# A change to a kernel

A Trainium2 kernel in raw Bass. Each change is traced through the code before it is run; then its result is given, and at the end why.

## The inputs

From the reference program:

~~~python
D_MODEL = 1024
BATCH = 1
SEQ = 512
DEPTH = 1
CHUNK = 64
Q_BLOCK = 128
MLA_HEADS = 8
MLA_NOPE = 64
MLA_ROPE = 32
MLA_QK = MLA_NOPE + MLA_ROPE
MLA_V = 64
Q_LORA = 256
KV_LORA = 128
ROPE_BASE = 10000.0
CA_HEADS = 8
CA_HEAD_DIM = 64
LEFT_CHUNKS = 8
BAND = (LEFT_CHUNKS + 1) * CHUNK
MAX_REL = 256
MLA_WIDTH = MLA_HEADS * MLA_V
CA_WIDTH = CA_HEADS * CA_HEAD_DIM
IN_WIDTHS = (Q_LORA, KV_LORA, MLA_ROPE, CA_WIDTH, CA_WIDTH, CA_WIDTH, D_MODEL, D_MODEL)
IN_WIDTH = Q_LORA + KV_LORA + MLA_ROPE + 3 * CA_WIDTH + 2 * D_MODEL
N_GROUPS = 4
EXPERTS_PER_GROUP = 8
N_EXPERTS = N_GROUPS * EXPERTS_PER_GROUP
TOP_K = 2
EXPERT_FF = 256
NORM_EPS = 1e-6
NEG_INF = -1e30
N_MOD = 6
D_MIX = 2 * D_MODEL
D_ATT = D_MIX // 2
ATT_HEAD_DIM = 64
ATT_HEADS = D_ATT // ATT_HEAD_DIM
ATT_STEPS = 128
DILATIONS = (1, 4, 16)
D_SSM = D_MIX - D_ATT
SSM_HEAD_DIM = 64
SSM_HEADS = D_SSM // SSM_HEAD_DIM
SSM_GROUPS = 2
SSM_STATE = 128
CONV_WIDTH = 4
CHUNK_2 = 128
NORM_EPS_2 = 1e-5
def setup_inputs(seed=0):
    out = dict(first_inputs(seed))
    for name, value in second_inputs(seed + 1).items():
        if name != "x":
            out[name + "_2"] = value
    return out
def setup_inputs(seed=0):
    import zlib
    import numpy as np
    out = dict(_drawn_inputs(seed))
    spreads = {}
    factors = {'g_mix': 3.245,
     'g_q': 8.0,
     'g_kv': 3.425,
     'b_re': 11.138,
     'conv_b_2': 3.549,
     'ln_b_2': 2.675,
     'b_rg': 5.2,
     'g_ffn': 2.872}
    for name, (base, spread) in spreads.items():
        noise = np.random.default_rng([zlib.crc32(name.encode()), seed]).standard_normal(out[name].shape)
        drawn = base * np.exp(spread * noise) if base else spread * noise
        out[name] = __import__('jax').numpy.asarray(drawn.astype(out[name].dtype))
    for name, factor in factors.items():
        out[name] = (out[name] * factor).astype(out[name].dtype)
    return out
~~~

## The kernel

This version passes the check below. Parts that the changes do not touch are left out, as marked.

~~~python
from contextlib import ExitStack
import numpy as np
import concourse.bass as bass
from concourse import mybir
F32 = mybir.dt.float32
F32R = mybir.dt.float32r
I32 = mybir.dt.int32
ALU = mybir.AluOpType
ACT = mybir.ActivationFunctionType
AX_X = mybir.AxisListType.X
P = 128
T = 512
TT = T // P
D = 1024
KT = D // P
# ... lines 16 to 39 left out
V_NAMES = [("c", 8), ("b_ada", 48), ("g_mix", 8), ("g_ffn", 8), ("g_final", 8), ("g_q", 2), ("g_kv", 1),
           ("conv_w", 48), ("conv_b", 12), ("att_g", 8), ("ssm_g", 8), ("ln_g", 8), ("ln_b", 8),
# ... lines 42 to 53 left out
def build(nc, xT_d, vec_d, rows_d, pos_d, rel_d, wr_d, wdt_d, pre_d, moe_d, post_d, out_d):
    ctx = ExitStack()
    with ctx:
# ... lines 57 to 67 left out
        RC, RCr = region("RC", [P, KT, T])
        RD, RDr = region("RD", [P, KT, T])
# ... lines 70 to 78 left out
        RINV = sb("RINV", [P, T])
        MASK = sb("MASK", [P, T])
        ident = sb("ident", [P, P])
        ones = sb("ones", [P, P])
        upper = sb("upper", [P, P])
        vec = sb("vec", [P, NV])
        rows = sb("rows", [P, NR])
        small = sb("small", [P, 256])
        w_r = sb("w_r", [P, KT, 64])
        wdt = w_r[:, :, 36:52]
        iota64 = sb("iota64", [P, SLOTS])
        nqi = sb("nqi", [1, 1], I32)
        units = sb("units", [1, 2, SLOTS], I32)
        cpad = sb("cpad", [P, KT, 32 + ADA_WIDE - 1])
        ps = [ctx.enter_context(nc.psum_tensor(f"ps{i}", [P, T], F32)) for i in range(8)]
        ext_d = nc.dram_tensor("ext_scratch", [HG, 640], F32, kind="Internal").ap()
        exp_d = nc.dram_tensor("expert_rows", [ZERO_ROW + P, D], F32, kind="Internal").ap()
        mod = small[:, 8:56]
        A1 = small[:, 56:64]
        A2 = small[:, 64:72]
        gt1h = small[:, 72:80]
        rowsum = small[:, 80:96]
        rsinv = small[:, 96:112]
        eps1 = small[:, 112:113]
        eps2 = small[:, 113:114]
        cnt = small[:, 114:118]
        rcol = small[:, 114:118]
        aneg = small[:, 120:136]
        tok_w = small[:, 144:152].rearrange("p (j t) -> p j t", j=2)
        tok_row = small[:, 152:160].bitcast(I32)
        slot_w = small[:, 160:162]
        strip_sum = small[:, 180:196]
        half_sum = small[:, 196:232]
        rinv_c = small[:, 232:236]
        late_w = small[:, 164:180].rearrange("p (t e) -> p t e", t=TT)
        ada_rows = [RF[:, 4, :], RF[:, 5, :], RC[:, 4, :]]
        def ada_cols(g, at):
            n = len(ADA_GROUPS[g])
            return at[:, 0:4 * n].rearrange("p (b j) -> p j b", j=n)
        def ada_mods(g, at):
            return at.rearrange("p (j b) -> p j b", b=4)
        def nmax(n, s):
            i = 140 + n % 2 * 2 + s
            return small[:, i:i + 1]
        def sums(n, s):
            i = n // 4 % 2 * 8 + T_ORDER[n % 4] * 2 + s
            return rowsum[:, i:i + 1]
        def pair_sums(tile, pair):
            return tile[:, pair % 2 * 8:pair % 2 * 8 + 8]
        def probs(n):
            return (SB, PB)[n % 2]
        def turned_probs(n):
            return (PTB, OTK)[n % 2]
        TURNED = (0, 1, 2)
# ... lines 133 to 138 stand in the diff
        cosT, sinT = PB[:, 0, :], PB[:, 1, :]
        qlT, kvT, krT = RH[:, 0:2, :], RH[:, 2, :], RH[:, 3, :]
        qnT, kvnT = RH[:, 4:6, :], RH[:, 6, :]
        qbT, kbT = RC[:, 0:4, :], RC[:, 4:8, :]
        vb, va = RF[:, 0:4, :], RF[:, 4:8, :]
        oaT, obT = RH[:, 0:4, :], RH[:, 4:8, :]
        RBf = RB[:, :, :].rearrange("p a b -> p (a b)")
        RCf = RC[:, :, :].rearrange("p a b -> p (a b)")
        w_r_in = RCf[:, 0:288].rearrange("p (k n) -> p k n", k=KT)
        wdt_in = RCf[:, 288:416].rearrange("p (k n) -> p k n", k=KT)
        REf = RE[:, :, :].rearrange("p a b -> p (a b)")
        RFf = RF[:, :, :].rearrange("p a b -> p (a b)")
        RDf = RD[:, :, :].rearrange("p a b -> p (a b)")
        RHf = RH[:, :, :].rearrange("p a b -> p (a b)")
        RGf = RG[:, :, :].rearrange("p a b -> p (a b)")
        h2_hi, h2_lo = (r.rearrange("p (t a) c -> p t (a c)", t=TT) for r in (RCr, RGr))
        h2_raw = RGf.rearrange("p (t d) -> p t d", t=TT)
        posm = RBf[:, 0:(MAXPASS * N_EXP + 1) * TT]
        sg = RBf[:, 1040:1552].rearrange("p (a x) -> p a x", a=2)
        hid = MASK[:, :].rearrange("p (a f) -> p a f", a=2)
        hidT = RINV[:, :].rearrange("p (a f s) -> p a f s", a=2, f=2)
        pos0 = RBf[:, 1552:1552 + N_EXP * TT].rearrange("p (t e) -> p t e", t=TT)
        OHr = RDr[:, 0:4, :].rearrange("p (a b) (c s) -> p a (b c) s", a=2, c=2)
        slots_by_token = RDr[:, 0:2, :]
        late_z = RHr[:, :, :].rearrange("p (u s x) c -> p u s (x c)", u=2, s=2)
        Z = RDf[:, 2048:4096].rearrange("p (a d) -> p a d", a=2)
        Xg = RHf.rearrange("p (a k s) -> p a k s", a=2, k=KT)
        Xu = SB[:, 1, :].rearrange("p (k s) -> p k s", k=KT)
        OHu = RBr[:, :, :].rearrange("p a b -> p (a b)")[:, 1680:1680 + TT * SLOTS].rearrange("p (t s) -> p t s", t=TT)
        top_rows = [r.rearrange("p (t d) -> p t d", t=TT) for r in (RCf, RGf)]
        moe_homes = [r[:, a:a + 4, :].rearrange("p a b -> p (a b)") for r in (RE, RF) for a in (0, 4)]
        moe_homes += [ring[:, a:a + 2, :].rearrange("p a d -> p (a d)") for a in (8, 0, 10, 2, 4, 6)]
        moe_homes += [PQ[:, :, :].rearrange("p a c -> p (a c)"), RBf[:, 2048:4096]]
        earlier = OTK[:, 0, 256:256 + (TT - 1) * N_EXP].rearrange("p (t e) -> p t e", t=TT - 1)
        chosen = OTK[:, 0, 0:TT * N_EXP].rearrange("p (t e) -> p t e", t=TT)
        xg_tok = RHf.rearrange("p (t h c) -> p t h c", t=TT, h=SSM_H)
        d_col = small[:, 240:248]
        decay = REf[:, 0:2048].rearrange("p (h l) -> p h l", h=SSM_H)
        xgd = REf[:, 2048:3072].rearrange("p (h c) -> p h c", h=SSM_H)
        y_off = REf[:, 3072:4096].rearrange("p (h c) -> p h c", h=SSM_H)
        convbuf = [REf[:, 0:T + 3], REf[:, 1024:1024 + T + 3]]
        b_tok = RFf[:, 2048:3072].rearrange("p (g t n) -> p g t n", g=2, t=TT)
        state = RFf[:, 3072:4096].rearrange("p (g x) -> p g x", g=2)
        dt_t, cs_t, tot_t, adt_t, sd_t, dte_t, dec_t, tmp_t = (
            MASK[:, i * 64:(i + 1) * 64].rearrange("p (t h) -> p t h", t=TT) for i in range(8))
        cs_rows = w_r[:, :, :].rearrange("p k n -> p (k n)")[:, 0:P]
        adt_all = MASK[:, 192:256]
        cbm = OTK[:, :, :].rearrange("p b (c g l) -> p (b c) g l", c=2, g=2)
        delta, lnm = RH[:, 0, :], RH[:, 1, :]
# ... lines 188 to 285 left out
        mixp = sem("mixp")
# ... lines 287 to 304 left out
        ln_ok = sem("ln_ok")
# ... lines 306 to 311 left out
        fin_ok = sem("fin_ok")
        out_done = sem("out_done")
        dve_c, act_c, pool_c = sem("dve_chain"), sem("act_chain"), sem("pool_chain")
        def V(name, i=0, n=1):
            return vec[:, V_AT[name] + i:V_AT[name] + i + n]
# ... lines 317 to 426 left out
        def group_ops(g):
# ... lines 428 to 430 left out
            if g == 1:
                return (lambda h, t: RD[:, h, t * P:(t + 1) * P], lambda h, w: RE[:, h, 0:w],
                        lambda h, j: va[:, j, h * 64:h * 64 + 64], lambda h: MASK[:, :])
            o = (g - 2) * HG
            return (lambda h, t: half(RC, h + o)[:, t * P:(t + 1) * P], lambda h, w: half(RD, h + o)[:, 0:w],
# ... lines 436 to 446 left out
        def _(sp):
            sp.dma_start(vec[:, :], vec_d).then_inc(c_in, 16)
            sp.dma_start(rows[:, :], rows_d.partition_broadcast(P)).then_inc(c_in, 16)
            def load_chunk(c):
                if c < 4:
                    if c == 3:
                        sp.wait_ge(ada_full, 1)
                    sp.dma_start(chunk_tiles(c),
                                 pre_d[4 * c:4 * c + 4].rearrange("t p d -> p t d")).then_inc(w_ada[c % 3], 16)
                    return
                sp.wait_ge(ada_full, c)
                for b in range(2):
                    n = 17 + 3 * (2 * (c - 4) + b)
                    sp.dma_start(ring[:, 4 + 2 * b:6 + 2 * b, :],
                                 pre_d[n:n + 2].rearrange("t p d -> p t d")).then_inc(w_ada[0], 16)
            def load_tile(m):
                if m >= 4:
                    sp.wait_ge(*used(m - 4))
                sp.dma_start(ring[:, home(m), :], pre_d[stored(m)]).then_inc(w_in[m % 4], 16)
            load_chunk(0)
            for a in (0, 4):
                sp.dma_start(RA[:, a:a + 4, :],
# ... lines 469 to 478 left out
            sp.wait_ge(ada_full, 10)
            sp.dma_start(ring[:, 4:7, :], pre_d[64:67].rearrange("t p d -> p t d")).then_inc(w_u, 16)
# ... lines 481 to 483 left out
            def load_pair(d):
                p, j = LOADS[d]
                sp.dma_start(moe_tile(d).rearrange("p (u d) -> p u d", u=2), pairs[p, j]).then_inc(w_moe[d % MOE_HOMES], 16)
            sp.wait_ge(biased, NU)
            load_chunk(10)
            for m in range(M_G + 4, M_Q2 - 4):
                load_tile(m)
            load_pair(0)
            load_pair(1)
            for m in range(M_Q2 - 4, M_Q2 - 2):
                load_tile(m)
                load_pair(2 + m % 2)
            load_chunk(11)
            for m in range(M_Q2 - 2, M_Q2):
                load_tile(m)
            sp.wait_ge(acc, PE_O + 6)
            load_pair(4)
            load_pair(5)
            sp.wait_ge(acc, PE_O + KT)
            load_pair(6)
            load_pair(7)
            sp.wait_ge(ada_full, 12)
            load_pair(8)
            load_pair(9)
            sp.wait_ge(sq_used, ST_H2 + KT)
            load_pair(10)
            sp.wait_ge(acc, PE_H + 8)
            load_pair(11)
            for d in range(MOE_HOMES, N_CUT):
                sp.wait_ge(moe_used, consumed(d - MOE_HOMES))
                load_pair(d)
            sp.wait_ge(list_ok, 1)
            n_over = sp.value_load(nqi[0:1, 0:1], min_val=1, max_val=MAX_UNITS)
            with sp.Fori(0, n_over) as q:
                at = sp.value_load(units[0:1, 1, bass.ds(q, 1)], min_val=0, max_val=N_EXP - 1)
                for j in range(PAIR_LOADS):
                    if j % 2 == 0:
                        sp.wait_ge(moe_used, N_CUT + j // 2 + 1 - PASS + q * PASS)
                    sp.dma_start(moe_tile(j // 2)[:, j % 2 * D:j % 2 * D + D],
                                 moe_d[bass.ds(at * PAIR_LOADS + j, 1)].squeeze(0)).then_inc(w_moe[j // 2], 16)
            for d in range(N_CUT + 3, len(LOADS)):
                if d - MOE_HOMES in range(N_CUT, N_CUT + 3):
                    sp.wait_ge(moe_used, d - MOE_HOMES + 1 - PASS + n_over * PASS)
                else:
                    sp.wait_ge(moe_used, consumed(d - MOE_HOMES, n_over))
                load_pair(d)
            for n in range(N_POST):
                if n == 2:
                    sp.wait_ge(g_in[TT - 1], 32)
                if n < RING:
                    sp.wait_ge(moe_used, consumed((5, 7, 8, 9)[n // 2] + len(LOADS) // MOE_HOMES * MOE_HOMES - MOE_HOMES, n_over))
# ... lines 535 to 543 stand in the diff
            mm = nc.tensor.matmul
            e_state = [0]
            def free_bank(e):
                assert e == e_state[0], (e, e_state[0])
                e_state[0] += 1
                if PE_Q2 + 4 <= e < PE_OT2:
                    pe.wait_ge(ev[e % 2], e // 2 - 1)
                elif PE_XT <= e < PE_BT:
                    if e >= PE_XT + 6:
                        b = e - PE_XT - 6
                        pe.wait_ge(ev[b], (PE_XT + 1 - b) // 2)
                elif e >= 2 and not PE_Q2 + 2 <= e < PE_OT2:
                    pe.wait_ge(ev[e % 2], e // 2)
            def column(e, w, x, free=None):
                free_bank(e)
                k_n = free or KT
                for k in range(k_n):
                    last = mm(bank(e)[:, :], w[:, k * P:(k + 1) * P], x(k), start=(k == 0), stop=(k == k_n - 1))
                last.then_inc(acc, 1)
            def split_tile(out, m, x, first=True, last=True, ready=None, n_k=KT):
                xh, xl = x
                pe.wait_ge(w_split, m + 1)
                for k in range(n_k):
                    if ready:
                        pe.wait_ge(*ready(k))
                    w = slice(k * P, (k + 1) * P)
                    mm(out, part(m)[:, w], xh(k), start=first and k == 0, stop=False)
                    mm(out, part(m)[:, w], xl(k), start=False, stop=False)
                    ins = mm(out, remainder(m)[:, w], xh(k), start=False, stop=last and k == n_k - 1)
                return ins
            def split_column(e, m, x, ready=None):
                free_bank(e)
                split_tile(bank(e)[:, :], m, x, ready=ready).then_inc(acc, 1)
            def split_two(e, m, x, ready, between=None):
                xh, xl = x
                free_bank(e)
                free_bank(e + 1)
                pe.wait_ge(w_split, m + 2)
                for k in range(KT):
                    pe.wait_ge(*ready(k))
                    w = slice(k * P, (k + 1) * P)
                    for i in range(2):
                        out = bank(e + i)[:, :]
                        mm(out, part(m + i)[:, w], xh(k), start=(k == 0), stop=False)
                        mm(out, part(m + i)[:, w], xl(k), start=False, stop=False)
                        last = mm(out, remainder(m + i)[:, w], xh(k), start=False, stop=(k == KT - 1))
                        if k == KT - 1:
                            last.then_inc(acc, 1)
                    if between:
# ... lines 593 to 610 left out
            def stats(at, n, b, ks=None):
                for k in ks or range(n):
                    pe.wait_ge(sq_ready, at + k + 1)
                    mm(ps[b][:, :], ones[:, :], SQ[:, (at + k) % 2, :], start=(k == 0),
                       stop=(k == n - 1)).then_inc(sq_used, 1)
            def stats_summed(at, n, b):
                pe.wait_ge(sq_used, at + n - 2)
                mm(ps[b][:, :], ones[:, :], SQ[:, 1, :], start=True, stop=False).then_inc(sq_used, 1)
                pe.wait_ge(sq_ready, at + n)
                mm(ps[b][:, :], ones[:, :], SQ[:, 0, :], start=False, stop=True).then_inc(sq_used, 1)
# ... lines 621 to 642 left out
            def attend(groups):
# ... lines 644 to 682 left out
                def spread(pair):
# ... lines 684 to 686 left out
                    for t in range(TT):
                        last = nc.tensor.transpose(ps[7][:, t * P:(t + 1) * P], RINV[:, t * P:(t + 1) * P], ident[:, :])
# ... lines 689 to 729 left out
            def up(e, pairs):
                free_bank(e)
                for n, (w, x) in enumerate(pairs):
                    for i, (a, b) in enumerate(((0, 0), (0, 1), (1, 0))):
# ... lines 734 to 791 left out
            for t in range(TT):
                last = mm(ps[4][:, 64 + t:65 + t], RINV[:, t * P:(t + 1) * P], ident[:, 0:1], start=True, stop=True)
# ... lines 794 to 809 left out
            mm(ps[3][:, N_EXP:P], ones[:, :], earlier[:, :, :].rearrange("p t e -> p (t e)"), start=False,
               stop=True).then_inc(pos_full, 1)
            for t in range(TT):
                last = mm(ps[4][:, 0:N_EXP], ones[:, :], chosen[:, t, :], start=(t == 0), stop=(t == TT - 1))
# ... lines 814 to 966 left out
            for a in range(2):
                mm(ps[4][:, :], ones[:, :], RC[:, a, :], start=(a == 0), stop=(a == 1)).then_inc(sq_used, KT // 2)
            for i in range(2, 8):
                split_column(PE_Q2 + i, M_Q2 + i, x2)
            for t in range(TT):
                last = mm(ps[5][:, t:t + 1], RINV[:, t * P:(t + 1) * P], ident[:, 0:1], start=True, stop=True)
# ... lines 973 to 1011 left out
            mm(ps[1][:, 64:128], ones[:, :], adt_all, start=True, stop=True)
# ... lines 1013 to 1055 left out
                    last.then_inc(yo_full, 1)
                    gate_tile(2 + 2 * c)
                    pe.wait_ge(yd_ok, c)
                    pe.wait_ge(y_tok, c)
                    for k in range(KT):
                        mm(ps[4 + k // 4][:, k % 4 * P:k % 4 * P + P], y_off[:, 2 * k:2 * k + 2, :], ident[:, :],
                           start=(k % 4 == 0), stop=False, is_transpose=True)
                pe.wait_ge(xg_ok, c + 1)
                for h in range(SSM_H):
                    if h % 4 == 0:
                        pe.wait_ge(mm_ok, 4 * c + h // 4 + 1)
                    out = ps[4 + h // 8][64 * (h % 2):64 * (h % 2) + 64, h // 2 % 4 * P:h // 2 % 4 * P + P]
                    last = mm(out, xg_tok[:, c, h, :], decay[:, h, :], start=(c == 0), stop=(c == 0 or h % 8 >= 6))
                last.then_inc(yd_full, 1)
                if c < TT - 1:
                    if c == 0:
                        pe.wait_ge(cb_ok, 2)
                    pe.wait_ge(xgd_ok, c + 1)
                    for g in range(2):
                        last = mm(ps[g][:, :], b_tok[:, g, c, :], REf[:, 2048 + g * T:2048 + (g + 1) * T], start=True, stop=True)
                    last.then_inc(st_full, 1)
                    spread_sums(c + 1, (0, 1))
                    gate_tile(3 + 2 * c)
                    spread_sums(c + 1, (2, 3))
            gate_tile(9)
            stats_summed(ST_AT, KT, 2)
            for i in range(Z_BEHIND, 16):
                gate_tile(i)
            parts = (two(RHr, REr), two(RFr, RGr))
            for i in range(KT):
                e = PE_OUT + i
                if i == KT - 1:
                    pe.wait_ge(rsum_ok, KT - 3)
                    mm(ps[4][:, :], ones[:, :], SQ[:, 1, :], start=True, stop=True).then_inc(mu_full, 1)
                for last in range(2):
                    m = M_OUT + 2 * i + last
                    s = OUT_ORDER[m - M_OUT][1]
                    if s == 0:
                        free_bank(e)
                    elif i >= 2:
                        pe.wait_ge(s_out, i - 1)
                    ready = None
                    if i == 0:
                        ready = (lambda k: (s_lo, k + 1)) if s else (lambda k: (x_lo, 16 + k + 1))
                    out = ps[i % 2] if s else bank(e)
                    split_tile(out[:, :], m, parts[s], ready=ready).then_inc(*((acc, 1) if last else (half_used, 1)))
                    if i == 0 and last:
                        stats_summed(ST_SS, KT, 3)
            pe.wait_ge(cen_ok, KT - 1)
# ... lines 1105 to 1120 stand in the diff
        def quad(ap):
            return ap.rearrange("p (a b) -> p a b", a=4)
        def blocks(ap):
            return ap.rearrange("p (t c) -> p t c", t=TT)
        def backwards(ap):
            return blocks(ap)[:, :, ::-1]
        def s1_dst(i):
            b = bank(PE_S1 + i)
            if i < 2:
                return [(qlT[:, i, :], b[:, :])], 1.0
            if i == 2:
                return [(kvT, b[:, :])], 1.0
            if i == 3:
                return [(krT, b[:, :])], 1.0
            if i < 8:
                return [(backwards(qbT[:, i - 4, :]), blocks(b[:, :]))], 0.125
            if i < 12:
                return [(kbT[:, i - 8, :], b[:, :])], 1.0
            raise ValueError(i)
        def heads_out(k):
            return blocks(RH[:, k, :]) if k < PAIRS else backwards(RH[:, k, :])
        def halves(ap):
            return ap.rearrange("p (a b) -> p a b", a=2)
        def v_dst(e, j):
            return [(vb[:, j % 2 * 2:j % 2 * 2 + 2, j // 2 * 256:j // 2 * 256 + 256], halves(bank(e)[:, :]))], 1.0
        def u_dst(c):
            b = bank(PE_U + c)
            if c < 4:
                return [(RD[0:64, 2 * c, :], b[0:64, :]), (RD[64:128, 2 * c + 1, :], b[64:128, :])], MLA_SCALE
            if c < 8:
                return [((OTK if c % 2 == 0 else PTB)[:, (c - 4) // 2, :], b[:, :])], MLA_SCALE
            if c < 12:
                j = c - 8
                return [(RE[0:64, 2 * j, :], b[0:64, :]), (RE[64:128, 2 * j + 1, :], b[64:128, :])], 1.0
            return [(va[:, c - 12, :], b[:, :])], 1.0
        def q2_dst(i):
            b = bank(PE_Q2 + i)
            if i < 8:
                return RC[:, i, :], b[:, :], 0.125
            return RD[:, i - 8, :], b[:, :], 1.0
        def v2_dst(i, a):
            j = i - 16
            return v2[:, j % 2 * 2 + a, j // 2 * 256:j // 2 * 256 + 256], bank(PE_Q2 + i)[:, a * 256:a * 256 + 256]
        @block.scalar
        def _(act):
            A = nc.scalar.activation
            links = [0]
            def link(ins):
                links[0] += 1
                ins.then_inc(act_c, 1)
                act.wait_ge(act_c, links[0])
            def evict(e, what):
                pairs, scale = what
                act.wait_ge(acc, e + 1)
                for dst, src in pairs:
                    ins = A(dst, src, ACT.Copy, scale=scale)
                ins.then_inc(ev[e % 2], 1)
            def norm(idx, at, n, b, src, ready, eps):
                for k in range(n):
# ... lines 1180 to 1182 left out
                    A(SQ[:, (at + k) % 2, :], src(k), ACT.Square).then_inc(sq_ready, 1)
                root(idx, at, n, b, eps)
            def square(at, k, src):
                act.wait_ge(sq_used, at + max(k - 1, 0))
                A(SQ[:, 0 if k else 1, :], src, ACT.Square).then_inc(sq_ready, 1)
            def root(idx, at, n, b, eps):
# ... lines 1189 to 1191 left out
                link(A(RINV[:, :], ps[b][:, :], ACT.Ln, scale=1.0 / (n * P), bias=eps))
                A(RINV[:, :], RINV[:, :], ACT.Exp, scale=-0.5).then_inc(rinv_ok, 1)
# ... lines 1194 to 1199 left out
            def attend(groups, before_last=None):
                first, last_n = groups[0] * NPU, (groups[-1] + 1) * NPU
                def soft(n):
# ... lines 1203 to 1205 left out
                    for s in range(2):
# ... lines 1207 to 1209 left out
                        A(probs(n)[:, s, 0:w], ps[2 * (n % 2) + s][:, 0:w], ACT.Exp, scale=-1.0, bias=nmax(n, s),
# ... lines 1211 to 1238 left out
            A(cpad[:, :, ADA_WIDE - 1], V("c", 0, 8), ACT.Silu).then_inc(cact_ok, 1)
# ... lines 1240 to 1247 left out
            for k in range(KT):
                act.wait_ge(mod_h, k + 1)
                A(RBr[:, k, :], RD[:, k, :], ACT.Identity, bias=mod[:, k:k + 1]).then_inc(x_hi, 1)
# ... lines 1251 to 1384 left out
            for k in range(KT):
                act.wait_ge(x1_ok, KT + k + 1)
                A(RBr[:, k, :], RA[:, k, :], ACT.Copy, scale=V("g_final", k)).then_inc(x_hi, 1)
                A(RC[:, k, :], RA[:, k, :], ACT.Square).then_inc(sq_ready, 1)
# ... lines 1389 to 1391 left out
            for i in range(24):
                if i < 22:
                    hi(M_Q2 + i + 4)
                if i >= 16:
# ... lines 1396 to 1399 left out
                    for a in range(2):
                        dst, src = v2_dst(i, a)
                        t = i % 2 * 2 + a
                        ins = A(dst, src, ACT.Copy, scale=rcol[:, t:t + 1])
# ... lines 1404 to 1416 left out
            for i in range(13):
                if i < 12:
# ... lines 1419 to 1422 left out
                    if i == 10:
# ... lines 1424 to 1426 left out
                        A(tmp_t[:, :, :], tmp_t[:, :, :], ACT.Ln, bias=ones[:, 0:1]).then_inc(sp2, 1)
# ... lines 1428 to 1446 left out
            def gated(i):
# ... lines 1448 to 1450 left out
                else:
                    k = i - KT
                    square(ST_SS, k, RG[:, k, :])
                    A(RFr[:, k, :], RG[:, k, :], ACT.Copy, scale=V("ssm_g", k)).then_inc(s_hi, 1)
# ... lines 1455 to 1460 left out
            A(sd_t[:, :, :], cs_t[:, :, :], ACT.Exp)
            A(dec_t[:, :, :], tot_t[:, :, :], ACT.Exp)
            A(dte_t[:, :, :], tmp_t[:, :, :], ACT.Exp).then_inc(sp2, 1)
            decays(0, (0, 1))
            hi(M_Z + 3)
            gate_out(1)
            decays(0, (2, 3))
            hi(M_Z + 4)
            gate_out(2)
            gated(0)
            for c in range(1, TT):
                decays(c, (0, 1))
                for i in (2 * c + 1, 2 * c + 2):
                    hi(M_Z + i + 2)
                    gate_out(i)
                    gated(i - 2)
                    if i % 2:
                        decays(c, (2, 3))
            hi(M_Z + 11)
            gate_out(9)
            gated(7)
            root(5, ST_AT, KT, 2, eps2)
            def mix_parts(dst, src, ks):
                for k in ks:
                    act.wait_ge(mixn, k + 1)
                    A(dst[:, k, :], src[:, k, :], ACT.Copy).then_inc(x_hi, 1)
            for i in range(Z_BEHIND, 16):
                hi(M_Z + i + 2)
                gate_out(i)
                if i == Z_BEHIND:
                    gated(i - 2)
                gated(i - 1)
                if i < Z_BEHIND + 4:
                    j = 2 * (i - Z_BEHIND)
                    mix_parts(RHr, RB, (j, j + 1))
            gated(15)
            hi(M_OUT + 2)
            root(6, ST_SS, KT, 3, eps2)
            for m in range(M_OUT + 3, M_OUT + 2 * KT):
                hi(m)
            act.wait_ge(x_lo, 16 + KT)
            for k in range(KT):
                if k == KT - 1:
                    nc.scalar.preload_act_table_set("natural_log_exp_and_others")
                act.wait_ge(cen_ok, k + 1)
                A(RB[:, k, :], RC[:, k, :], ACT.Square).then_inc(sq_ready, 1)
            act.wait_ge(d_ok, 1)
            A(SQ[:, 1, :], SQ[:, 0, :], ACT.Square).then_inc(sq_ready, 1)
            act.wait_ge(sq_used, ST_VAR + KT)
# ... lines 1510 to 1518 stand in the diff
            links = [0]
            def link(ins):
                links[0] += 1
                ins.then_inc(dve_c, 1)
                dve.wait_ge(dve_c, links[0])
            def evict(e, what):
                pairs, scale = what
                dve.wait_ge(acc, e + 1)
                for dst, src in pairs:
                    ins = v.tensor_scalar(dst, src, scale, None, ALU.mult) if scale != 1.0 else v.tensor_copy(dst, src)
                ins.then_inc(ev[e % 2], 1)
            def lo(m):
                dve.wait_ge(w_hi, m + 1)
                v.tensor_tensor(remainder(m), arrival(m)[2], part(m).bitcast(F32), ALU.subtract).then_inc(w_split, 1)
            def sq_add(at, k):
                dve.wait_ge(sq_ready, at + k + 1)
                v.tensor_tensor(SQ[:, 1, :], SQ[:, 1, :], SQ[:, 0, :], ALU.add).then_inc(sq_used, 1)
            def ada_out(group):
                dve.wait_ge(ada_full, ADA_GROUPS[group][-1] + 1)
                v.tensor_copy(ada_rows[group], ps[3 + group % 2][:, :]).then_inc(ada_ev, 1)
            def attend(groups, before_last=None):
                first, last_n = groups[0] * NPU, (groups[-1] + 1) * NPU
                def bias_max(n, s):
                    g, p, t = n // NPU, n % NPU // TT, T_ORDER[n % TT]
                    w = (t + 1) * P
                    if n == s == 0:
                        dve.wait_ge(bias_ok, 1)
                    if g >= 2 and n % TT == s == 0:
                        dve.wait_ge(bias_ok, 1 + (g - 2) * HG + 2 * p + 2)
                    dve.wait_ge(s_full, 2 * n + s + 1)
                    scored = ps[2 * (n % 2) + s][:, 0:w]
                    v.tensor_tensor_reduce(scored, scored, group_ops(g)[3](2 * p + s)[:, T - w:T], -1.0, 3e38,
                                           ALU.add, ALU.min, nmax(n, s)).then_inc(biased, 1)
                def evict_pt(n):
                    w = (T_ORDER[n % TT] + 1) * P
                    dve.wait_ge(pt_full, 2 * n + 1)
                    if n >= 2:
                        dve.wait_ge(pv_done, n - 1)
                    v.tensor_copy(turned_probs(n)[:, 0, 0:w], ps[4][:, 0:w]).then_inc(pt_ready[0], 1)
                def invert(pair):
                    dve.wait_ge(p_ready, 2 * TT * (pair + 1))
                    if pair >= 2:
                        dve.wait_ge(r_full, pair - 1)
                    v.reciprocal(pair_sums(rsinv, pair), pair_sums(rowsum, pair)).then_inc(rs_ready, 1)
                def normalise(pair):
                    dve.wait_ge(o_raw, pair + 1)
                    dve.wait_ge(r_full, pair + 1)
                    heads = OT_DST[pair // PAIRS][:, pair % PAIRS, :]
                    v.tensor_tensor(heads, heads, ps[7][:, :], ALU.mult).then_inc(o_ready, 1)
# ... lines 1568 to 1586 left out
            def angles(quarter, dst):
                posf, ang, turns, red = OTK[:, 1, :], SB[:, 0, :], SB[:, 1, :], PB[:, 0, :]
                if quarter == 0.0:
                    dve.wait_ge(pos_in, 16)
                    link(v.tensor_copy(posf, OTK[:, 0, :].bitcast(I32)))
                    link(v.tensor_scalar(ang, posf, V("inv"), None, ALU.mult))
# ... lines 1593 to 1607 left out
            link(v.tensor_tensor(ada_mods(0, mod[:, 0:16]), ada_cols(0, ps[0]), ada_mods(0, V("b_ada", 0, 16)), ALU.add))
            link(v.scalar_tensor_tensor(A1, mod[:, 8:16], 1.0, V("g_mix", 0, 8), ALU.add, ALU.mult))
            dve.wait_ge(rinv_ok, 1)
            def h_rest(k):
                dve.wait_ge(x_hi, k + 1)
                v.scalar_tensor_tensor(RGr[:, k, :], RD[:, k, :], mod[:, k:k + 1], RBr[:, k, :].bitcast(F32),
                                       ALU.add, ALU.subtract).then_inc(h_lo, 1)
            for k in range(KT):
                v.scalar_tensor_tensor(RD[:, k, :], RA[:, k, :], A1[:, k:k + 1], RINV[:, :], ALU.mult,
# ... lines 1617 to 1622 left out
            for i in range(12):
# ... lines 1624 to 1632 left out
                if i == 7:
# ... lines 1634 to 1636 left out
                    link(v.tensor_scalar(sinT, sinT, V("sign"), None, ALU.mult))
# ... lines 1638 to 1644 left out
                if i == 8:
                    dve.wait_ge(rinv_ok, 2)
                    dve.wait_ge(ev[1], 1)
                    for k in range(2):
                        v.scalar_tensor_tensor(qnT[:, k, :], qlT[:, k, :], V("g_q", k), RINV[:, :], ALU.mult,
# ... lines 1650 to 1652 left out
                if i == 10:
                    dve.wait_ge(rinv_ok, 3)
                    v.scalar_tensor_tensor(kvnT, kvT, V("g_kv"), RINV[:, :], ALU.mult, ALU.mult).then_inc(lat_n, 1)
# ... lines 1656 to 1672 left out
            v.tensor_tensor(ada_mods(1, mod[:, 16:40]), ada_cols(1, ps[1]), ada_mods(1, V("b_ada", 16, 24)),
                            ALU.add).then_inc(mod_ok, 2)
            dve.wait_ge(mod_ok, 2)
            link(v.scalar_tensor_tensor(A2, mod[:, 32:40], 1.0, V("g_ffn", 0, 8), ALU.add, ALU.mult))
# ... lines 1677 to 1679 left out
            for r in range(2):
# ... lines 1681 to 1684 left out
                for h in range(4):
                    hh, o = 4 * r + h, 64 if h % 2 == 0 else 32
                    ins = v.tensor_tensor(RD[o:o + 32, hh, :], SB[32 * h:32 * h + 32, 0, :],
# ... lines 1688 to 1730 left out
            link(v.tensor_tensor(ada_mods(2, mod[:, 40:48]), ada_cols(2, ps[5]), ada_mods(2, V("b_ada", 40, 8)), ALU.add))
# ... lines 1732 to 1736 left out
            v.tensor_tensor(PTB[:, 0, :], ps[0][:, :], RINV[:, :], ALU.mult).then_inc(heads_sb, 1)
# ... lines 1738 to 1744 left out
            def first_max(src, n, top, oh, index):
                link(v.tensor_reduce(top, src, AX_X, ALU.max))
                c = r3(256, n)
                link(v.tensor_tensor(c, src, top.unsqueeze(2).to_broadcast([P, TT, n]), ALU.is_equal))
# ... lines 1749 to 1839 left out
            def token_rows():
# ... lines 1841 to 1852 left out
                for j, oh in enumerate((oh1, oh2)):
# ... lines 1854 to 1941 left out
            for k in range(KT + 1):
# ... lines 1943 to 1948 left out
                if k:
                    dve.wait_ge(x_hi, KT + k)
                    v.scalar_tensor_tensor(RFr[:, k - 1, :], RA[:, k - 1, :], V("g_final", k - 1),
                                           RBr[:, k - 1, :].bitcast(F32), ALU.mult, ALU.subtract).then_inc(x_lo, 1)
            dve.wait_ge(sq_ready, ST_F + KT)
            v.tensor_tensor(RC[:, 0:4, :], RC[:, 0:4, :], RC[:, 4:8, :], ALU.add).then_inc(sum_ok, 1)
            dve.wait_ge(sum_ok, 1)
            v.tensor_tensor(RC[:, 0:2, :], RC[:, 0:2, :], RC[:, 2:4, :], ALU.add).then_inc(sum_ok, 1)
            lo(M_Q2 + 2)
            lo(M_Q2 + 3)
            def scaled(i):
                dst, src, scale = q2_dst(i)
                dve.wait_ge(acc, PE_Q2 + i + 1)
                v.scalar_tensor_tensor(dst, src, scale, RINV[:, :], ALU.mult, ALU.mult).then_inc(ev[i % 2], 1)
# ... lines 1963 to 1983 left out
            for i in range(24):
# ... lines 1985 to 2003 left out
                if i >= 16:
                    k = i - 16
                    v.scalar_tensor_tensor(RA[:, k, :], RA[:, k, :], V("g_final", k), RINV[:, :], ALU.mult, ALU.mult)
# ... lines 2007 to 2021 left out
            for i in range(12):
# ... lines 2023 to 2039 left out
                link(v.tensor_scalar(tile, buf[:, 0:T], V("conv_w", 4 * i), V("conv_b", i), ALU.mult, ALU.add))
                for w in range(1, 4):
                    ins = v.scalar_tensor_tensor(tile, buf[:, w:w + T], V("conv_w", 4 * i + w), tile, ALU.mult, ALU.add)
# ... lines 2043 to 2117 left out
            def state_rest(k):
                dve.wait_ge(s_hi, k + 1)
                v.scalar_tensor_tensor(RGr[:, k, :], RG[:, k, :], V("ssm_g", k), RFr[:, k, :].bitcast(F32), ALU.mult,
# ... lines 2121 to 2126 left out
            for i in range(Z_BEHIND, 16):
                lo(M_Z + i + 2)
                if i < Z_BEHIND + 4:
                    for k in (2 * (i - Z_BEHIND), 2 * (i - Z_BEHIND) + 1):
                        v.scalar_tensor_tensor(RB[:, k, :], RB[:, k, :], V("att_g", k), RINV[:, :], ALU.mult,
# ... lines 2132 to 2142 left out
            gated(15)
            lo(M_OUT + 2)
            dve.wait_ge(rinv_ok, 7)
            def state_out(i):
                dve.wait_ge(*((acc, PE_OUT + 1) if i == 0 else (half_used, i + 1)))
                link(v.tensor_tensor(PB[:, i % 2, :], ps[i % 2][:, :], RINV[:, :], ALU.mult))
                dve.sem_inc(s_out, 1)
            def centre(k):
                v.scalar_tensor_tensor(RC[:, k, :], ps[4][:, :], -1.0 / (D - 2 * P), RA[:, k, :], ALU.mult,
                                       ALU.add).then_inc(cen_ok, 1)
            for i in range(KT):
                e = PE_OUT + i
                if i + 1 < KT:
                    lo(M_OUT + 2 * i + 3)
                    if i + 2 < KT:
                        lo(M_OUT + 2 * i + 4)
                if 2 <= i < KT - 1:
                    first = RA[:, 0, :] if i == 2 else SQ[:, 1, :]
                    if i > 2:
                        dve.wait_ge(rsum_ok, i - 2)
                    v.tensor_tensor(SQ[:, 1, :], first, RA[:, i - 1, :], ALU.add).then_inc(rsum_ok, 1)
                if i == KT - 1:
                    dve.wait_ge(mu_full, 1)
                    for k in range(KT - 1):
                        centre(k)
                state_out(i)
                link(v.scalar_tensor_tensor(RA[:, i, :], RA[:, i, :], ALPHA, PB[:, i % 2, :], ALU.mult, ALU.add))
                if i == KT - 1:
                    v.scalar_tensor_tensor(RA[:, i, :], ps[4][:, :], -1.0 / (D - 2 * P), RA[:, i, :], ALU.mult,
                                           ALU.add).then_inc(r_ok, 1)
                    dve.wait_ge(r_ok, i + 1)
                    dve.wait_ge(acc, e + 1)
                    v.tensor_tensor(RC[:, i, :], RA[:, i, :], bank(e)[:, :], ALU.add).then_inc(cen_ok, 1)
                    continue
                dve.wait_ge(acc, e + 1)
                v.tensor_tensor(RA[:, i, :], RA[:, i, :], bank(e)[:, :], ALU.add).then_inc(r_ok, 1)
                dve.wait_ge(r_ok, i + 1)
                dve.sem_inc(ev[e % 2], 1)
            dve.sem_inc(rinv_used, 1)
            dve.wait_ge(mu_full, 2)
            v.tensor_scalar(SQ[:, 0, :], ps[2][:, :], 1.0 / D, None, ALU.mult).then_inc(d_ok, 1)
            dve.wait_ge(d_ok, 1)
            def moved(k):
                v.tensor_tensor(RC[:, k, :], RC[:, k, :], SQ[:, 0, :], ALU.subtract).then_inc(d_ok, 1)
            moved(KT - 5)
            dve.wait_ge(sq_ready, ST_VAR + KT + 1)
            dve.wait_ge(sq_used, ST_VAR + KT - 1)
            v.scalar_tensor_tensor(SQ[:, 1, :], ps[5][:, :], 1.0 / D, SQ[:, 1, :], ALU.mult,
                                   ALU.subtract).then_inc(sq_used, 1)
# ... lines 2192 to 2198 stand in the diff
                                           ALU.mult).then_inc(ln_ok, 1)
                    continue
                if k == len(TURNED):
# ... lines 2202 to 2209 stand in the diff
            g = nc.gpsimd
            links = [0]
            def link(ins):
                links[0] += 1
                ins.then_inc(pool_c, 1)
                pool.wait_ge(pool_c, links[0])
            link(g.memset(ones[:, :], 1.0))
            link(g.memset(ident[:, :], 0.0))
            link(g.memset(cpad[:, :, :], 0.0))
            g.memset(eps1, EPS1)
            g.memset(eps2, EPS2)
            link(g.affine_select(out=ident[:, :], in_=ident[:, :], compare_op=ALU.not_equal, fill=1.0, base=0,
                                 pattern=[[-1, P]], channel_multiplier=1))
            link(g.affine_select(out=upper[:, :], in_=ones[:, :], compare_op=ALU.is_ge, fill=0.0, base=0,
                                 pattern=[[1, P]], channel_multiplier=-1))
            link(g.tensor_tensor(strip_sum, ident[:, 0:16], ident[:, 32:48], ALU.add))
            link(g.tensor_tensor(strip_sum, strip_sum, ident[:, 64:80], ALU.add))
            link(g.tensor_tensor(strip_sum, strip_sum, ident[:, 96:112], ALU.add))
            pool.sem_inc(consts, 1)
            g.memset(w_r[:, :, 52:64], 0.0)
            g.tensor_tensor(half_sum, ident[:, 0:36], ident[:, 64:100], ALU.add)
            g.iota(iota64[:, :], [[1, SLOTS]], base=0, channel_multiplier=0, allow_small_or_imprecise_dtypes=True)
            pool.wait_ge(rev_in, 16)
            g.tensor_copy(ext_row[:, 0:255], ext_row[:, 255:256].to_broadcast([HG, 255])).then_inc(ext_ok, 1)
            link(g.memset(MASK[:, :], 0.0))
            g.memset(MASK[0:64, 448:512], NEG)
            pool.wait_ge(w_hi, 2)
            pool.wait_ge(w_split, 1)
            g.tensor_tensor(remainder(1), arrival(1)[2], part(1).bitcast(F32), ALU.subtract).then_inc(w_split, 1)
            pool.wait_ge(w_split, 2)
            pool.wait_ge(h_lo, KT)
            g.memset(RE[96:128, 0:8:2, :], 0.0)
            g.memset(RE[0:32, 1:8:2, :], 0.0)
            g.memset(RD[96:128, 0:8:2, :], 0.0)
            link(g.memset(RD[0:32, 1:8:2, :], 0.0))
            pool.sem_inc(zero_ok, 1)
            pool.wait_ge(bias_in, 16)
            g.memset(bias_hc[64:128, :, 448:512], NEG).then_inc(bias_ok, 1)
            pool.wait_ge(bias_ok, 1)
            def widen(pair):
                pool.wait_ge(rs_ready, pair + 1)
                if pair:
                    pool.wait_ge(r_full, pair)
                g.tensor_copy(RINV[:, :].rearrange("p (a b) -> p a b", a=8),
                              pair_sums(rsinv, pair).unsqueeze(2).to_broadcast([P, 8, 64])).then_inc(rs_wide, 1)
            pool.wait_ge(sq_used, ST_H2)
            link(g.memset(SQ[:, :, :], 0.0))
            for i in range(MAX_OVER + 1):
                g.dma_start(exp_d[SURPLUS_ROW + i * P:SURPLUS_ROW + (i + 1) * P, :],
# ... lines 2259 to 2326 left out
            g.tensor_scalar(g_moved, V("ln_g", 0, 8), -1.0 / D, None, ALU.mult)
            g.tensor_scalar(minus_d, ident[:, :], -float(D), None, ALU.mult).then_inc(delta_ok, 1)
# ... lines 2329 to 2335 left out
            for k in range(KT - 2, KT):
                g.tensor_tensor(RD[:, k, :], RC[:, k, :], SQ[:, 0, :], ALU.subtract).then_inc(mixp, 1)
# ... lines 2338 to 2342 left out
def kernel(**inputs):
# ... lines 2344 to 2380 left out
    parts = {"c": _cols(a["c"][0]), "b_ada": _cols(a["b_ada"][0]), "g_mix": _cols(a["g_mix"][0]),
# ... lines 2382 to 2385 left out
             "ssm_g": _cols(a["ssm_norm_g_2"][0]), "ln_g": _cols(a["ln_g_2"][0]), "ln_b": _cols(a["ln_b_2"][0]),
# ... lines 2387 to 2402 left out
~~~

## The check

Each version is built for the chip and then run in the instruction-level simulator with its race detector on. The run must end, and the outputs must be finite and agree with the reference within bounds. A version can fail by a data race, a semaphore race, a deadlock, NaN or inf, wrong values, a read of memory that it has not written, or a refusal by the build. The simulator fills memory that was never written with NaN and refuses most reads of bytes that still belong to an earlier tile.

## Change 1, to the kernel above

~~~diff
--- before.py
+++ after.py
@@ -133,6 +133,9 @@
         MOVED_BANKS = (0, 3, 1)
         minus_d = w_r[:, :, :].rearrange("p k n -> p (k n)")[:, 0:P]
         g_moved = small[:, 248:256]
+        FINAL = (3, 4, 5, 6, 7, 0, 1, 2)
+        def final(k):
+            return (RD if k >= KT - 2 else RC)[:, k, :]
         def zbuf(i):
             return (SB, PB)[i % 4 // 2][:, i % 2, :]
         ext_row = PTB[0:HG, :, :].rearrange("p a b -> p (a b)")[:, 0:640]
@@ -535,9 +538,9 @@
                 else:
                     sp.wait_ge(*used(M_Q2 + n - RING))
                 sp.dma_start(ring[:, n % RING, :], post_d[stored_post(n)]).then_inc(arrival(M_Q2 + n)[0], 16)
-            for k in range(KT):
-                sp.wait_ge(fin_ok, k + 1)
-                sp.dma_start(out_d[k * P:(k + 1) * P, :], RC[:, k, :]).then_inc(out_done, 16)
+            for n, k in enumerate(FINAL):
+                sp.wait_ge(fin_ok, n + 1)
+                sp.dma_start(out_d[k * P:(k + 1) * P, :], final(k)).then_inc(out_done, 16)
             sp.wait_ge(out_done, 16 * KT)
         @block.tensor
         def _(pe):
@@ -1105,16 +1108,18 @@
             mm(ps[2][:, :], ones[:, :], RC[:, KT - 2, :], start=True, stop=False)
             pe.wait_ge(s_out, KT)
             pe.wait_ge(delta_ok, 2)
-            for b, k in zip(MOVED_BANKS, TURNED):
+            for b, k in zip(MOVED_BANKS[:2], TURNED):
                 mm(ps[b][:, :], minus_d, RC[:, k, :], start=True, stop=False)
-                mm(ps[b][:, :], ones[:, :], RC[:, KT - 2, :], start=False, stop=False)
             pe.wait_ge(sq_used, ST_VAR + KT - 2)
             mm(ps[5][:, :], ones[:, :], RB[:, 0, :], start=True, stop=False)
             pe.wait_ge(cen_ok, KT)
             mm(ps[2][:, :], ones[:, :], RC[:, KT - 1, :], start=False, stop=True).then_inc(mu_full, 1)
             pe.wait_ge(sq_ready, ST_VAR + KT)
             mm(ps[5][:, :], ones[:, :], RB[:, KT - 1, :], start=False, stop=True).then_inc(sq_used, 1)
-            for b in MOVED_BANKS:
+            for b, k in zip(MOVED_BANKS, TURNED):
+                if b == MOVED_BANKS[2]:
+                    mm(ps[b][:, :], minus_d, RC[:, k, :], start=True, stop=False)
+                mm(ps[b][:, :], ones[:, :], RC[:, KT - 2, :], start=False, stop=False)
                 mm(ps[b][:, :], ones[:, :], RC[:, KT - 1, :], start=False, stop=True).then_inc(mu_full, 1)
         def tok_dst(view, t, hf):
             return view[:, t, hf * T:(hf + 1) * T]
@@ -1510,9 +1515,9 @@
             act.wait_ge(rinv_used, 7)
             link(A(RINV[:, :], SQ[:, 1, :], ACT.Ln, bias=eps2))
             A(RINV[:, :], RINV[:, :], ACT.Exp, scale=-0.5).then_inc(rinv_ok, 1)
-            for k in range(KT):
-                act.wait_ge(ln_ok, k + 1)
-                A(RC[:, k, :], RC[:, k, :], ACT.Identity, bias=V("ln_b", k)).then_inc(fin_ok, 1)
+            for n, k in enumerate(FINAL):
+                act.wait_ge(ln_ok, n + 1)
+                A(final(k), final(k), ACT.Identity, bias=V("ln_b", k)).then_inc(fin_ok, 1)
         @block.vector
         def _(dve):
             v = nc.vector
@@ -2192,7 +2197,7 @@
             for k in range(KT - 4, KT - 2):
                 moved(k)
             dve.wait_ge(rinv_ok, 8)
-            for k in range(KT):
+            for k in FINAL:
                 if k in TURNED:
                     dve.wait_ge(mu_full, 3 + k)
                     v.scalar_tensor_tensor(RC[:, k, :], ps[MOVED_BANKS[k]][:, :], g_moved[:, k:k + 1], RINV[:, :], ALU.mult,
@@ -2202,8 +2207,7 @@
                     dve.wait_ge(d_ok, KT - 1 - len(TURNED))
                 if k >= KT - 2:
                     dve.wait_ge(mixp, 16 + k - KT + 3)
-                src = RD if k >= KT - 2 else RC
-                v.scalar_tensor_tensor(RC[:, k, :], src[:, k, :], V("ln_g", k), RINV[:, :], ALU.mult,
+                v.scalar_tensor_tensor(final(k), final(k), V("ln_g", k), RINV[:, :], ALU.mult,
                                        ALU.mult).then_inc(ln_ok, 1)
         @block.gpsimd
         def _(pool):
~~~

### Trace

1. The hunks, in order.
- Hunk 1 adds `FINAL = (3, 4, 5, 6, 7, 0, 1, 2)` and `final(k)`, which is RD[:, k] for k of 6 and 7 and RC[:, k] otherwise.
- Hunk 2 (sync queue): the output DMAs follow FINAL, wait `fin_ok` n+1 and read `final(k)`.
- Hunk 3 (TensorE): only banks 0 and 3 get their `minus_d` matmul early. Bank 1's `minus_d` matmul and all three banks' RC[6] matmuls move behind the closing matmuls of ps[2] and ps[5]. `mu_full` is touched.
- Hunk 4 (ScalarE): the bias pass is in place on `final(k)`, in FINAL order, with `ln_ok` and `fin_ok`.
- Hunk 5 (VectorE): the loop order becomes FINAL.
- Hunk 6 (VectorE): the output of blocks 6 and 7 goes to RD instead of RC.

2. Hunk 1, coverage and shape. FINAL holds each of 0..7 once, eight entries, equal to KT = D // P = 8. `final(k)` is [128, 512] from `RC` or `RD`, both declared `[P, KT, T]`. Both names exist before any engine block calls the function. The printed text has no other use of the name `final`; `g_final` is only a string key.

3. Hunk 2, counts. First trip n=0, k=3: wait `fin_ok` 1, rows 384:512 from RC[3]. Trip n=3, k=6: wait 4, rows 768:896 from RD[6]. Last trip n=7, k=2: wait 8, rows 256:384 from RC[2]. Eight DMAs add 16 each, and `sp.wait_ge(out_done, 16 * KT)` asks 128. The Trainium skill's page "DMA: Bandwidth & Descriptors" warns that an intermediate value of a shared semaphore proves nothing about one transfer; only the full 128 is waited on, so every transfer has landed.

4. Hunk 3, bank groups. `zip(MOVED_BANKS[:2], TURNED)` gives (0,0) and (3,1). Each runs start=True, stop=False. The second loop:
- (0,0): RC[6], then RC[7] with stop, `mu_full` +1.
- (3,1): the same.
- (1,2): `b == MOVED_BANKS[2]` is 1 == 1, so `minus_d` on RC[2] with start, then RC[6], then RC[7] with stop.

Could the groups disturb each other's accumulation while open together? The open groups sit in banks 0, 3, 2 and 5, one per bank. The skill's page "PSUM — Partial Sum Buffer" says a starting matmul clears the written bits of its own 2 KiB bank only. Each bank keeps its order minus_d, RC[6], RC[7], as before, so the sums are the same.

5. `mu_full` values. The SQ sum in the i == KT-1 branch gives 1. The closing ps[2] matmul gives 2. The three banks give 3, 4, 5 in the order 0, 3, 1. VectorE reads ps[MOVED_BANKS[k]] after `mu_full` 3+k: k=0 waits 3 for bank 0, k=1 waits 4 for bank 3, k=2 waits 5 for bank 1. All five increments come from TensorE, whose matmuls complete in program order by the skill, so each value names one matmul. When VectorE reads bank 0, TensorE may still be writing banks 3 or 1, which are different banks. No collision there.

6. Operands of the moved matmuls. RC[2] and RC[6] are written by `centre(k)`, with `cen_ok` 3 and 7; TensorE passes `pe.wait_ge(cen_ok, KT - 1)` first. RC[7] needs `cen_ok` 8, waited before the ps[2] stop. `minus_d` and `g_moved` stand behind `delta_ok` 2, which still precedes every `minus_d` matmul. Bank 1 was last read by `state_out(7)` (7 % 2 = 1), and `pe.wait_ge(s_out, KT)` stays ahead of the late start.

7. Does a later read by TensorE now meet an overwrite of its operand? RC[6] and RC[7] are read until `mu_full` 5, and VectorE now reaches blocks 6 and 7 before any `mu_full` wait above 2. With the old destination that would be a race. The new destination is RD: `v.scalar_tensor_tensor(final(k), final(k), ...)`. ScalarE also works on RD there. Nothing in the final passes writes RC[6] or RC[7] any more, which closes it. RC[0] and RC[1] are overwritten after `mu_full` 3 and 4, past their `minus_d` reads. RC[2] is overwritten after `mu_full` 5, and its read by TensorE now comes earlier in that same group, so it is covered.

8. Blocks 3, 4, 5 run first. Their inputs are the outputs of `moved(3)`, `moved(4)`, `moved(5)`. `d_ok` is 1 after the tensor_scalar, then 2, 3, 4. At k=3, `dve.wait_ge(d_ok, KT - 1 - len(TURNED))` asks 4, which covers all three; k=3 is the first trip, so trips 4 and 5 inherit it. The skill's VectorE page warns that same-engine read-after-write needs a semaphore, and this is it. The printed matmuls here read RC[0], RC[1], RC[2], RC[6], RC[7] only. The squaring pass by ScalarE read every RC block before `sq_ready` ST_VAR + KT + 1, waited before the loop.

9. Blocks 6 and 7 in RD. GpSimd writes `g.tensor_tensor(RD[:, k, :], RC[:, k, :], SQ[:, 0, :], ...)` with `mixp` +1. VectorE waits 16 + 6 - 8 + 3 = 17 and then 18, the same numbers and the same k as before. Its new writes into RD come after GpSimd's completed writes. Older readers of RD had to be ordered before GpSimd's write, which lies in front, so the new writer inherits that order. GpSimd does not read RD here in the printed lines, and SQ[:, 0] is not rewritten after `d_ok` 1. The waits in front of the GpSimd loop are left out.

10. Could the new order form a cycle? VectorE now waits `mixp` 18 before consuming banks 0, 3, 1. TensorE's second loop has no wait inside, and nothing printed on TensorE or GpSimd waits for `ln_ok`. `rinv_ok` 8 comes from ScalarE after `sq_used`, whose VectorE increment precedes the loop. The ps[2] stop no longer sits behind the RC[6] matmuls; it can only come sooner. No cycle in the printed lines.

11. `ln_ok` and `fin_ok`. All eight trips increment `ln_ok`, the three turned ones through the `continue` branch. VectorE order is 3,4,5,6,7,0,1,2. ScalarE trip n=0 waits 1 and takes block 3; n=4 waits 5 and takes block 7 in RD; n=5 waits 6 and takes block 0; n=7 waits 8 and takes block 2. Bias `V("ln_b", k)` and gain `V("ln_g", k)` or `g_moved[:, k:k + 1]` are indexed by block, not by trip. `fin_ok` n+1 then names the same block on the sync queue. ScalarE and VectorE are strict FIFO by the skill, so the counts hold.

12. Legality. ScalarE and VectorE in place on an SBUF slice start at partition 0 with the same shape. The fp32 matmul operands are unchanged, and no space is added.

13. Weighing. No fault appears. The riskiest new access is VectorE's early write of blocks 6 and 7 while TensorE still reads RC[6] and RC[7]; `return (RD if k >= KT - 2 else RC)[:, k, :]` sends it to RD, and the `mixp` wait orders it behind GpSimd. What remains is the unseen waits before GpSimd's RD writes. The forecast is that the version passes.

Verdict before the run: it passes the check (chance of passing: 94 in 100).

### Result

The version passed the check. It also gave the right result on a Trainium2 chip.

## Why change 1 passed

A near version failed with a data race:

~~~text
RaceCondition: Single-core race (core 0)
WRITE(RC) without proper synchronization with prior op READ(RC) which is PE instruction #5490, but this WRITE is only synchronized with PE instructions through #5484.
Prior Instruction I-7486 :  PE Matmult out=[dt.float32@ps1_set:[[512, 128], [1, 512]]] in=[dt.float32@RC_set+3072:[[4096, 128], [1, 512]], dt.float32@ones_set:[[128, 128], [1, 128]]] start_tensor_calc=False stop_tensor_calc=False tile_size=(128, 128) tile_position=(0, 0) 
[cut]
~~~

From that version to this one:

~~~diff
--- before.py
+++ after.py
@@ -135,4 +135,6 @@
         g_moved = small[:, 248:256]
         FINAL = (3, 4, 5, 6, 7, 0, 1, 2)
+        def final(k):
+            return (RD if k >= KT - 2 else RC)[:, k, :]
         def zbuf(i):
             return (SB, PB)[i % 4 // 2][:, i % 2, :]
@@ -539,5 +541,5 @@
             for n, k in enumerate(FINAL):
                 sp.wait_ge(fin_ok, n + 1)
-                sp.dma_start(out_d[k * P:(k + 1) * P, :], RC[:, k, :]).then_inc(out_done, 16)
+                sp.dma_start(out_d[k * P:(k + 1) * P, :], final(k)).then_inc(out_done, 16)
             sp.wait_ge(out_done, 16 * KT)
         @block.tensor
@@ -1516,5 +1518,5 @@
             for n, k in enumerate(FINAL):
                 act.wait_ge(ln_ok, n + 1)
-                A(RC[:, k, :], RC[:, k, :], ACT.Identity, bias=V("ln_b", k)).then_inc(fin_ok, 1)
+                A(final(k), final(k), ACT.Identity, bias=V("ln_b", k)).then_inc(fin_ok, 1)
         @block.vector
         def _(dve):
@@ -2206,6 +2208,5 @@
                 if k >= KT - 2:
                     dve.wait_ge(mixp, 16 + k - KT + 3)
-                src = RD if k >= KT - 2 else RC
-                v.scalar_tensor_tensor(RC[:, k, :], src[:, k, :], V("ln_g", k), RINV[:, :], ALU.mult,
+                v.scalar_tensor_tensor(final(k), final(k), V("ln_g", k), RINV[:, :], ALU.mult,
                                        ALU.mult).then_inc(ln_ok, 1)
         @block.gpsimd
~~~

Blocks 6 and 7 are where this could have broken. Before the change VectorE ran in order 0 to 7 and passed `dve.wait_ge(mu_full, 3 + k)` with value 5 at k=2, so every TensorE read of `RC[:, KT - 2, :]` and `RC[:, KT - 1, :]` was complete before their results were written into `RC`. With `FINAL` those blocks come before the waits for 3, 4 and 5, and the change also moves the `RC[:, KT - 2, :]` matmuls behind the close of ps[5].

`final(k)` keeps it right: blocks 6 and 7 are scaled, biased and stored from `RD`, and the `mixp` waits for 17 and 18 order that write after GpSimd's write of `RD`.

The near version kept `RC` as the destination. Its message names matmul #5490, reading `RC_set+3072` (6 × 512, block 6) into ps1 with start and stop both False: the middle matmul of bank 1's group. Counting one instruction per matmul back from it, #5484 is the ps[5] close, the one that feeds `sq_used`. The message does not name the writer; it is likely VectorE's scaling of block 6. The deciding rule, that a write must wait for a semaphore covering the earlier read on another engine, comes from the message and the code's waits.

The trace in hindsight. The forecast was right. Step 7 decided it: with the old destination the early blocks would meet TensorE's reads, and `final(k)` sends them to RD. The near version's message bears this out for block 6. Recounted: `mu_full` 3, 4, 5 for banks 0, 3, 1; `d_ok` 4 at k=3; `mixp` 17 and 18; `out_done` 8 × 16 = 128. Steps 9 and 10 rested partly on left-out lines, namely the waits ahead of GpSimd's `RD` writes; the pass settles those for the simulator, and the separate correct result on a Trainium2 chip agrees.

To carry over. When a loop over blocks is reordered, check which in-place writes were protected only by a wait met on an earlier trip, and whether the other engine's reads of those blocks still finish before the write or the write now goes to another buffer.
